# Earlier rotary-table computation and re-interleaved conv layer-norm, latent, key and value preparation in the middle of the trunk

A Trainium2 kernel in Tile, reviewed for correctness before it was run.

## The reference

~~~python
import jax, jax.numpy as jnp
from jax import lax
import numpy as np
D_MODEL = 1024
BATCH = 1
SEQ = 1024
DEPTH = 1
N_GROUPS = 4
GROUP_WIDTH = D_MODEL // N_GROUPS
D_MIX = N_GROUPS * GROUP_WIDTH
CONV_KERNEL = 31
MLA_HEADS = 4
MLA_NOPE = 64
MLA_ROPE = 32
MLA_V = GROUP_WIDTH // MLA_HEADS
MLA_Q_RANK = 192
MLA_KV_RANK = 128
ROPE_BASE = 10000.0
ATTN_BLOCK = 128
POOL_WINDOWS = (2, 4, 8, 16)
POOL_CH = GROUP_WIDTH // len(POOL_WINDOWS)
GMLP_HEADS = 4
GMLP_HEAD_DIM = GROUP_WIDTH // GMLP_HEADS
GMLP_CHUNK = 128
D_FF = 4 * D_MODEL
NORM_EPS = 1e-6
D_CONV_IN = 2 * GROUP_WIDTH
D_MLA_IN = MLA_Q_RANK + MLA_KV_RANK + MLA_ROPE
D_POOL_IN = GROUP_WIDTH
D_GMLP_IN = 2 * GROUP_WIDTH
D_IN = D_CONV_IN + D_MLA_IN + D_POOL_IN + D_GMLP_IN
kernel_name = "hybrid_parallel_head_group_trunk"
def rms_norm(x, g):
    xf = x.astype(jnp.float32)
    y = xf * lax.rsqrt(jnp.mean(xf * xf, axis=-1, keepdims=True) + NORM_EPS)
    return (y * g.astype(jnp.float32)).astype(x.dtype)
def layer_norm(x, g, b):
    xf = x.astype(jnp.float32)
    mu = jnp.mean(xf, axis=-1, keepdims=True)
    var = jnp.mean(jnp.square(xf - mu), axis=-1, keepdims=True)
    y = (xf - mu) * lax.rsqrt(var + NORM_EPS)
    return (y * g.astype(jnp.float32) + b.astype(jnp.float32)).astype(x.dtype)
def rope_tables(positions):
    inv_freq = ROPE_BASE ** (-jnp.arange(0, MLA_ROPE, 2, dtype=jnp.float32) / MLA_ROPE)
    ang = positions.astype(jnp.float32)[..., None] * inv_freq
    return jnp.cos(ang), jnp.sin(ang)
def apply_rope(x, cos, sin):
    xf = x.astype(jnp.float32)
    x1, x2 = jnp.split(xf, 2, axis=-1)
    return jnp.concatenate([x1 * cos - x2 * sin, x2 * cos + x1 * sin], axis=-1).astype(x.dtype)
def conv_module(z, dw_w, dw_b, ln_g, ln_b, pw_w):
    a, g = jnp.split(z, 2, axis=-1)
    y = a * jax.nn.sigmoid(g)
    y = lax.conv_general_dilated(
        y, dw_w[:, None, :], window_strides=(1,), padding=[(CONV_KERNEL - 1, 0)],
        dimension_numbers=('NWC', 'WIO', 'NWC'), feature_group_count=GROUP_WIDTH) + dw_b
    y = jax.nn.silu(layer_norm(y, ln_g, ln_b))
    return y @ pw_w
def causal_block_attention(q, k, v):
    b, s, h, dk = q.shape
    n_blk = s // ATTN_BLOCK
    scale = dk ** -0.5
    q_blocks = q.reshape(b, n_blk, ATTN_BLOCK, h, dk).transpose(1, 0, 2, 3, 4)
    key_pos = jnp.arange(s)
    def attend(args):
        q_blk, blk = args
        scores = jnp.einsum('bqhd,bkhd->bhqk', q_blk, k).astype(jnp.float32) * scale
        query_pos = blk * ATTN_BLOCK + jnp.arange(ATTN_BLOCK)
        mask = key_pos[None, :] <= query_pos[:, None]
        probs = jax.nn.softmax(jnp.where(mask, scores, -jnp.inf), axis=-1).astype(v.dtype)
        return jnp.einsum('bhqk,bkhd->bqhd', probs, v)
    out = lax.map(attend, (q_blocks, jnp.arange(n_blk)))
    return out.transpose(1, 0, 2, 3, 4).reshape(b, s, h, v.shape[-1])
def latent_attention(z, cos, sin, q_norm_g, w_uq, kv_norm_g, w_ukv):
    b, s, _ = z.shape
    c_q, c_kv, k_rope = jnp.split(z, (MLA_Q_RANK, MLA_Q_RANK + MLA_KV_RANK), axis=-1)
    q = (rms_norm(c_q, q_norm_g) @ w_uq).reshape(b, s, MLA_HEADS, MLA_NOPE + MLA_ROPE)
    kv = (rms_norm(c_kv, kv_norm_g) @ w_ukv).reshape(b, s, MLA_HEADS, MLA_NOPE + MLA_V)
    q_nope, q_rope = jnp.split(q, (MLA_NOPE,), axis=-1)
    k_nope, v = jnp.split(kv, (MLA_NOPE,), axis=-1)
    q_rope = apply_rope(q_rope, cos[:, :, None, :], sin[:, :, None, :])
    k_rope = apply_rope(k_rope, cos, sin)[:, :, None, :]
    q = jnp.concatenate([q_nope, q_rope], axis=-1)
    k = jnp.concatenate([k_nope, jnp.broadcast_to(k_rope, (b, s, MLA_HEADS, MLA_ROPE))], axis=-1)
    return causal_block_attention(q, k, v).reshape(b, s, MLA_HEADS * MLA_V)
def multiscale_pool(z, pool_w, pool_scale):
    b, s, c = z.shape
    zf = z.astype(jnp.float32)
    csum = jnp.concatenate([jnp.zeros((b, 1, c), jnp.float32), jnp.cumsum(zf, axis=1)], axis=1)
    t = jnp.arange(s)
    outs = []
    for g, w in enumerate(POOL_WINDOWS):
        sl = slice(g * POOL_CH, (g + 1) * POOL_CH)
        lo = jnp.maximum(t + 1 - w, 0)
        win_sum = csum[:, 1:, sl] - csum[:, lo, sl]
        count = jnp.minimum(t + 1, w).astype(jnp.float32)
        y = win_sum / count[None, :, None] - zf[..., sl]
        outs.append(jnp.einsum('bsc,cd->bsd', y, pool_w[g].astype(jnp.float32)))
    return (jnp.concatenate(outs, axis=-1) * pool_scale.astype(jnp.float32)).astype(z.dtype)
def spatial_gating(z, norm_g, ws, bs):
    b, s, _ = z.shape
    u, v = jnp.split(z, 2, axis=-1)
    v = rms_norm(v, norm_g).reshape(b, s // GMLP_CHUNK, GMLP_CHUNK, GMLP_HEADS, GMLP_HEAD_DIM)
    causal = jnp.tril(jnp.ones((GMLP_CHUNK, GMLP_CHUNK), dtype=ws.dtype))
    gate = jnp.einsum('hij,bnjhd->bnihd', ws * causal, v) + bs.T[None, None, :, :, None]
    return u * gate.reshape(b, s, GROUP_WIDTH)
def setup_inputs(seed: int = 0) -> dict:
    key = jax.random.key(seed)
    ks = jax.random.split(key, 24)
    def normal(k, shape, scale):
        return jax.random.normal(k, shape, jnp.float32) * scale
    def gain(k, shape):
        return 1.0 + normal(k, shape, 0.05)
    positions = (jnp.arange(SEQ, dtype=jnp.int32)[None, :]
                 + jax.random.randint(ks[1], (BATCH, 1), 0, 1024, dtype=jnp.int32))
    return {
        'x': normal(ks[0], (BATCH, SEQ, D_MODEL), 1.0),
        'positions': positions,
        'mix_norm_g': gain(ks[2], (DEPTH, D_MODEL)),
        'w_in': normal(ks[3], (DEPTH, D_MODEL, D_IN), D_MODEL ** -0.5),
        'conv_dw_w': normal(ks[4], (DEPTH, CONV_KERNEL, GROUP_WIDTH), CONV_KERNEL ** -0.5),
        'conv_dw_b': normal(ks[5], (DEPTH, GROUP_WIDTH), 0.02),
        'conv_ln_g': gain(ks[6], (DEPTH, GROUP_WIDTH)),
        'conv_ln_b': normal(ks[7], (DEPTH, GROUP_WIDTH), 0.02),
        'conv_pw_w': normal(ks[8], (DEPTH, GROUP_WIDTH, GROUP_WIDTH), GROUP_WIDTH ** -0.5),
        'mla_q_norm_g': gain(ks[9], (DEPTH, MLA_Q_RANK)),
        'mla_w_uq': normal(ks[10], (DEPTH, MLA_Q_RANK, MLA_HEADS * (MLA_NOPE + MLA_ROPE)), MLA_Q_RANK ** -0.5),
        'mla_kv_norm_g': gain(ks[11], (DEPTH, MLA_KV_RANK)),
        'mla_w_ukv': normal(ks[12], (DEPTH, MLA_KV_RANK, MLA_HEADS * (MLA_NOPE + MLA_V)), MLA_KV_RANK ** -0.5),
        'pool_w': normal(ks[13], (DEPTH, len(POOL_WINDOWS), POOL_CH, POOL_CH), POOL_CH ** -0.5),
        'pool_scale': gain(ks[14], (DEPTH, GROUP_WIDTH)),
        'gmlp_norm_g': gain(ks[15], (DEPTH, GROUP_WIDTH)),
        'gmlp_ws': normal(ks[16], (DEPTH, GMLP_HEADS, GMLP_CHUNK, GMLP_CHUNK), GMLP_CHUNK ** -0.5),
        'gmlp_bs': 1.0 + normal(ks[17], (DEPTH, GMLP_HEADS, GMLP_CHUNK), 0.1),
        'group_norm_g': gain(ks[18], (DEPTH, N_GROUPS, GROUP_WIDTH)),
        'w_out': normal(ks[19], (DEPTH, D_MIX, D_MODEL), D_MIX ** -0.5),
        'ffn_norm_g': gain(ks[20], (DEPTH, D_MODEL)),
        'w_ff1': normal(ks[21], (DEPTH, D_MODEL, D_FF), D_MODEL ** -0.5),
        'w_ff2': normal(ks[22], (DEPTH, D_FF, D_MODEL), D_FF ** -0.5),
        'final_norm_g': gain(ks[23], (D_MODEL,)),
    }
def reference(x, positions, mix_norm_g, w_in, conv_dw_w, conv_dw_b, conv_ln_g, conv_ln_b, conv_pw_w,
              mla_q_norm_g, mla_w_uq, mla_kv_norm_g, mla_w_ukv, pool_w, pool_scale,
              gmlp_norm_g, gmlp_ws, gmlp_bs, group_norm_g, w_out, ffn_norm_g, w_ff1, w_ff2,
              final_norm_g):
    cos, sin = rope_tables(positions)
    split_at = (D_CONV_IN, D_CONV_IN + D_MLA_IN, D_CONV_IN + D_MLA_IN + D_POOL_IN)
    h = x
    for l in range(DEPTH):
        z = rms_norm(h, mix_norm_g[l]) @ w_in[l]
        z_conv, z_mla, z_pool, z_gmlp = jnp.split(z, split_at, axis=-1)
        o_conv = conv_module(z_conv, conv_dw_w[l], conv_dw_b[l], conv_ln_g[l], conv_ln_b[l], conv_pw_w[l])
        o_mla = latent_attention(z_mla, cos, sin, mla_q_norm_g[l], mla_w_uq[l], mla_kv_norm_g[l], mla_w_ukv[l])
        o_pool = multiscale_pool(z_pool, pool_w[l], pool_scale[l])
        o_gmlp = spatial_gating(z_gmlp, gmlp_norm_g[l], gmlp_ws[l], gmlp_bs[l])
        mixed = jnp.concatenate([rms_norm(o_conv, group_norm_g[l, 0]), rms_norm(o_mla, group_norm_g[l, 1]),
                                 rms_norm(o_pool, group_norm_g[l, 2]), rms_norm(o_gmlp, group_norm_g[l, 3])],
                                axis=-1)
        h = h + mixed @ w_out[l]
        f = jnp.square(jax.nn.relu(rms_norm(h, ffn_norm_g[l]) @ w_ff1[l]))
        h = h + f @ w_ff2[l]
    return rms_norm(h, final_norm_g)
_drawn_inputs = setup_inputs
def setup_inputs(seed=0):
    import zlib
    import numpy as np
    out = dict(_drawn_inputs(seed))
    spreads = {}
    factors = {'conv_dw_b': 3.403,
     'conv_ln_b': 7.512,
     'mla_q_norm_g': 2.918,
     'pool_scale': 3.129,
     'gmlp_norm_g': 5.846}
    for name, (base, spread) in spreads.items():
        noise = np.random.default_rng([zlib.crc32(name.encode()), seed]).standard_normal(out[name].shape)
        drawn = base * np.exp(spread * noise) if base else spread * noise
        out[name] = __import__('jax').numpy.asarray(drawn.astype(out[name].dtype))
    for name, factor in factors.items():
        out[name] = (out[name] * factor).astype(out[name].dtype)
    return out
~~~

## The kernel before

This version passed the check below.

Parts that the change does not touch are left out, as marked.

~~~python
import math
import numpy as np
import concourse.bass as bass
from concourse import mybir
F32 = mybir.dt.float32
F32R = mybir.dt.float32r
BF16 = mybir.dt.bfloat16
I32 = mybir.dt.int32
AF = mybir.ActivationFunctionType
ALU = mybir.AluOpType
AX = mybir.AxisListType
P = 128
NW = 5
NRAW = 2
NB = 8
NM = 2
NWARM = 16
T = 1024
NT = T // P
D = 1024
KD = D // P
FF = 4096
NFT = FF // P
GW = 256
CK = 31
NH = 4
EPS = 1e-6
NEG = -(2.0 ** 100)
QK_SCALE = 96 ** -0.5
WINDOWS = (2, 4, 8, 16)
TWO_PI = 2.0 * math.pi
RED1 = 6.28125
RED2 = float(np.float32(round((TWO_PI - RED1) * 2 ** 21) / 2 ** 21))
RED3 = float(np.float32(TWO_PI - RED1 - RED2))
MAGIC = 1.5 * 2.0 ** 23
C_PS = 0
C_LNG = 2
C_LNB = 4
C_DWB = 6
C_QG0 = 8
C_G1 = 9
C_KVG = 10
C_GG = 11
C_BS = 19
C_INVF = 23
C_PHASE = 24
C_PHN = 25
C_SIGN = 26
C_INVW = 27
C_RC = 29
C_DWW = 61
C_MIXG = C_DWW + 2 * CK
C_FFNG = C_MIXG + KD
NCOL = C_FFNG + KD
def trunk_kernel(tc, a):
# ... lines 56 to 60 left out
    with (
        tc.tile_pool(name="sb", bufs=1) as sb,
        tc.tile_pool(name="ps", bufs=1, space=bass.MemoryType.PSUM) as ps,
        tc.tile_pool(name="hbm", bufs=1, space=bass.MemoryType.DRAM) as hbm,
    ):
        _trunk(tc, nc, act, dve, pool, pe, sb, ps, hbm, a)
def _trunk(tc, nc, act, dve, pool, pe, sb, ps, hbm, a):
    LO, HI = slice(0, 64), slice(64, 128)
    PASSES = ((0, 0), (0, 1), (1, 0))
    def const(shape, name, dt=F32):
        return sb.tile(shape, dt, tag=name, name=name)
    BUFS = {"A": 4, "H": 4, "B": NB, "O": 4, "P": 4, "K": 4, "V": 4, "Z": 4}
    def U(tag, name, shape, dt=F32):
        return sb.tile([P] + shape, dt, tag=tag, name=name, bufs=BUFS[tag])
# ... lines 75 to 82 left out
    def wslot(name):
        return sb.tile([P, 1024], F32R, tag="w", name=name, bufs=2 * NW)
    def M(name, shape):
        return sb.tile([P] + shape, F32, tag="M", name=name, bufs=NM)
    def N(name):
        return sb.tile([P, 512], F32, tag="N", name=name, bufs=1)
    def E(name):
        return sb.tile([P, 512], F32, tag="e", name=name, bufs=1)
    def small(n, name, bufs=2):
        return sb.tile([P, n], F32, tag=name, name=name, bufs=bufs)
    def X(name):
        return ps.tile([P, 1024], F32, tag="X", name=name, bufs=2)
    def W(name):
        return ps.tile([P, 512], F32, tag="W", name=name, bufs=2)
    def K(name):
        return ps.tile([P, 512], F32, tag="K", name=name, bufs=1)
    def O(name):
        return ps.tile([P, 512], F32, tag="O", name=name, bufs=1)
# ... lines 101 to 103 left out
    def split_scaled(h, l, src, col):
        act.activation(h, src, AF.Copy, scale=col)
        dve.scalar_tensor_tensor(l, src, col, h.bitcast(F32), ALU.mult, ALU.subtract)
    def load_raw(src, n, name):
        raw = sb.tile([P, 1024], F32, tag="raw", name=name, bufs=NRAW)
        nc.sync.dma_start(raw[:, :n], src)
        return raw
    def split_w(raw, n, name, col=None, sub=None):
        w = HL(name)
        if sub is not None and sub is not dve:
            if col is not None:
                act.activation(raw[:, :n], raw[:, :n], AF.Copy, scale=col)
            act.activation(w[:, 0, :n], raw[:, :n], AF.Copy)
            sub.tensor_sub(w[:, 1, :n], raw[:, :n], w[:, 0, :n].bitcast(F32))
# ... lines 118 to 124 left out
    def mm3(out, lhs, rhs, start, stop, more=False):
        for i, (x, y) in enumerate(PASSES):
            pe.matmul(out, lhs(x), rhs(y), start=start and i == 0, stop=stop and i == 2, skip_group_check=more)
    def power(out, ssq, n, name, scale, expo):
        ms = small(n, name + "_ms")
        pool.tensor_scalar(ms, ssq, scale, EPS, ALU.mult, ALU.add)
        pool.tensor_tensor(out, ms, expo[:, :n], ALU.pow)
    def rstd(ssq, n, name, scale=1.0):
        rs = small(n, name + "_rs")
        power(rs, ssq, n, name, scale, nhalf)
        return rs
    cols = const([P, NCOL], "cols")
    ident = const([P, P], "ident")
    identb = const([P, P], "identb", BF16)
    maskb = const([P, P], "maskb", BF16)
    rmat = const([P, P], "rmat", F32R)
    ones2 = const([P, 2], "ones2")
    nhalf = const([P, 8], "nhalf")
    lnhalf = const([P, 4], "lnhalf")
    gmg = N("gmg")[:, 0:GW]
    ssx = const([P, NT], "ssx")
    rx = const([P, NT], "rx")
    ssh = const([P, NT], "ssh")
    rs2 = const([P, NT], "rs2")
    epsr = const([P, NT], "epsr")
    pool.memset(nhalf, -0.5)
    dve.memset(ones2, 1.0)
# ... lines 152 to 161 left out
    xraw = {}
    def load_xT(hf, kk):
        xraw[hf, kk] = U("O", "xraw", [1024])
        nc.sync.dma_start(xraw[hf, kk], a["xT"][hf, kk])
    def split_xT(hf, kk):
        raw = xraw[hf, kk]
        xT[hf][kk] = pair("B", "xT%d%d" % (hf, kk), [2, 512])
        for j in range(2):
            split_scaled(xT[hf][kk][0][:, j, :], xT[hf][kk][1][:, j, :], raw[:, j * 512:(j + 1) * 512],
                         cols[:, C_MIXG + 2 * kk + j:C_MIXG + 2 * kk + j + 1])
    def xk(hf, k, y, lo=0, hi=512):
        return xT[hf][k // 2][y][:, k % 2, lo:hi]
    xin = []
    def load_x(t):
        xin.append(U("V", "xin", [D]))
        nc.sync.dma_start(xin[t], a["x"][t])
    def x_stats(hf, rb):
        for t in range(4 * hf, 4 * hf + 4):
            xi = xin[t]
            act.activation(xi, xi, AF.Square, accum_out=ssx[:, t:t + 1])
        sl = slice(4 * hf, 4 * hf + 4)
        power(rx[:, sl], ssx[:, sl], 4, "xs", 1.0 / D, nhalf)
        b = W("rbb")
        for j in range(4):
            pe.transpose(b[:, j * P:(j + 1) * P], rx[:, 4 * hf + j:4 * hf + j + 1].broadcast_to([P, P]), ident)
        act.activation(rb[:, hf * 512:(hf + 1) * 512], b, AF.Copy)
    def zmm(b, w, hf, ks=range(KD)):
        for k in ks:
            mm3(b, lambda x: w[:, x, k * P:(k + 1) * P], lambda y: xk(hf, k, y), k == 0, k == KD - 1)
    ycv = [None, None]
    acc = [None, None]
    def conv_gate(i, hf, ba, bg):
        sl = slice(hf * 512, (hf + 1) * 512)
        th = M("th", [512])
        dve.tensor_mul(th, bg, rb[:, sl])
        dve.scalar_tensor_tensor(ba, ba, 0.5, rb[:, sl], ALU.mult, ALU.mult)
        act.activation(th, th, AF.Tanh, scale=0.5)
        dve.scalar_tensor_tensor(ycv[i].rearrange("p c n -> p n c")[:, hf * 256:(hf + 1) * 256],
                                 th.rearrange("p (n c) -> p n c", c=2), 1.0,
                                 ba.rearrange("p (n c) -> p n c", c=2), ALU.add, ALU.mult)
    wraw, wcm = [], []
    for i in range(2):
        wraw.append(sb.tile([P, 1024], F32, tag="raw", name="wcm%d_raw" % i, bufs=NRAW))
        wcm.append(HL("wcm%d" % i))
    for kk in range(4):
        xraw[0, kk] = U("O", "xraw", [1024])
        for j in range(2):
            nc.sync.dma_start(xraw[0, kk][:, j * 512:(j + 1) * 512], a["xT"][0, kk][:, j * 512:(j + 1) * 512])
            sl = slice(kk * 256, (kk + 1) * 256)
            nc.sync.dma_start(wraw[j][:, sl], a["w_cm"][j][:, sl])
    b = X("zc")
    for kk in range(4):
        sl = slice(kk * 256, (kk + 1) * 256)
        xT[0][kk] = pair("AH"[kk // 2], "xT0%d" % kk, [2, 512])
        for j in range(2):
            split_scaled(xT[0][kk][0][:, j, :], xT[0][kk][1][:, j, :], xraw[0, kk][:, j * 512:(j + 1) * 512],
                         cols[:, C_MIXG + 2 * kk + j:C_MIXG + 2 * kk + j + 1])
            split(wcm[j][:, 0, sl], wcm[j][:, 1, sl], wraw[j][:, sl])
        for k in (2 * kk, 2 * kk + 1):
            for j in range(2):
                zmm(b[:, j * 512:(j + 1) * 512], wcm[j], 0, [k])
    wraw.append(U("K", "wcm2_raw", [1024]))
    nc.sync.dma_start(wraw[2], a["w_cm"][2])
    wraw.append(U("K", "wcm3_raw", [1024]))
    nc.sync.dma_start(wraw[3], a["w_cm"][3])
    for t in range(4):
        load_x(t)
    nc.sync.dma_start(ident, a["ident"])
    for kk in range(4):
        load_xT(1, kk)
    nc.sync.dma_start(gmg, a["gm_g"].partition_broadcast(P))
    for t in range(4, 8):
        load_x(t)
    for i in (2, 3):
        wcm.append(split_w(wraw[i], 1024, "wcm%d" % i))
    rb = U("P", "rb", [T])
    x_stats(0, rb)
    for kk in range(4):
        split_xT(1, kk)
    x_stats(1, rb)
    mload = load_raw(a["masks"], 256, "mload")
    act.activation(identb, ident, AF.Copy)
    act.activation(maskb, mload[:, 0:P], AF.Copy)
    act.activation(rmat, mload[:, P:2 * P], AF.Copy)
    dve.tensor_scalar(lnhalf, cols[:, C_LNG:C_LNG + 4], 0.5, None, ALU.mult)
    for i in range(2):
        ycv[i] = U("P", "ycv%d" % i, [2, 512])
        acc[i] = U("K", "acc%d" % i, [2, 512])
    conv_gate(0, 0, b[:, 0:512], b[:, 512:])
    for i, hf in ((1, 0), (0, 1), (1, 1)):
        if (i, hf) == (0, 1):
            ba, bg = K("zc"), O("zc")
        else:
            b = X("zc")
            ba, bg = b[:, 0:512], b[:, 512:]
        zmm(ba, wcm[2 * i], hf)
        zmm(bg, wcm[2 * i + 1], hf)
        conv_gate(i, hf, ba, bg)
    def tap(i, lag_):
        q = C_DWW + i * CK + CK - 1 - lag_
        return cols[:, q:q + 1]
    hsum = const([P, 2 * (CK // 2)], "hsum")
    def conv_sums():
        for i in range(2):
            q = C_DWW + i * CK + 1
            w = cols[:, q:q + CK - 1].rearrange("p (m c) -> p m c", c=2)
            dve.tensor_add(hsum[:, i * (CK // 2):(i + 1) * (CK // 2)], w[:, :, 0], w[:, :, 1])
    def chain(out, src, taps):
        for k, c in taps:
            dve.scalar_tensor_tensor(out[:, k:], src[:, 0:512 - k], c, out[:, k:], ALU.mult, ALU.add)
    def conv_even_odd(i):
        x0, x1 = ycv[i][:, 0], ycv[i][:, 1]
        y0, y1 = acc[i][:, 0], acc[i][:, 1]
        b = E("conv_b")
        act.activation(y0, x0, AF.Copy, scale=tap(i, 0))
        act.activation(b, x1, AF.Copy, scale=tap(i, 1))
        chain(y0, x0, [(k, tap(i, 2 * k)) for k in range(1, CK // 2 + 1)])
        chain(b, x1, [(k, tap(i, 2 * k + 1)) for k in range(1, CK // 2)])
        bias = cols[:, C_DWB + i:C_DWB + i + 1]
        dve.scalar_tensor_tensor(y1, y0, bias, b, ALU.subtract, ALU.add)
        dve.tensor_scalar(y0[:, 0:1], y0[:, 0:1], bias, None, ALU.add)
        dve.scalar_tensor_tensor(y0[:, 1:], y0[:, 1:], bias, b[:, 0:511], ALU.add, ALU.add)
        dve.tensor_add(x0, x0, x1)
        def both(k):
            m = (i + 1) * (CK // 2) - 1 - k
            return hsum[:, m:m + 1]
        dve.scalar_tensor_tensor(y1, x0, both(0), y1, ALU.mult, ALU.subtract)
        chain(y1, x0, [(k, both(k)) for k in range(1, CK // 2)] + [(CK // 2, tap(i, CK - 1))])
    zp = [None, None]
    for i in range(2):
        w = load_w(a["w_cm"][4 + i], 1024, "wp%d" % i)
        b = X("zp")
        for hf in range(2):
            zmm(b[:, hf * 512:(hf + 1) * 512], w, hf)
        zp[i] = U("K", "zp%d" % i, [T])
        dve.tensor_mul(zp[i], b, rb)
    def addsh(dst, src, sh, rows):
        pool.tensor_tensor(dst[rows, sh:], src[rows, sh:], src[rows, :T - sh], ALU.add)
        pool.tensor_scalar(dst[rows, :sh], src[rows, :sh], 1.0, 0.0, ALU.mult, ALU.add)
    def window_out(win, i):
        rc = small(16, "rc16", 1)
        dve.tensor_mul(rc, win[:, 0:16], cols[:, C_RC + 16 * i:C_RC + 16 * (i + 1)])
        dve.tensor_sub(rc, rc, zp[i][:, 0:16])
        dve.scalar_tensor_tensor(zp[i], win, cols[:, C_INVW + i:C_INVW + i + 1], zp[i], ALU.mult, ALU.subtract)
        dve.tensor_copy(zp[i][:, 0:16], rc)
    ALL = slice(0, P)
    wa_, wb_ = U("Z", "win_a", [T]), U("Z", "win_b", [T])
    addsh(wb_, zp[0], 1, LO)
    addsh(wa_, zp[0], 1, HI)
    addsh(wb_, wa_, 2, HI)
    window_out(wb_, 0)
    wa_, wb_, wc_ = U("Z", "win_a", [T]), U("Z", "win_b", [T]), U("Z", "win_c", [T])
    addsh(wc_, zp[1], 1, ALL)
    addsh(wb_, wc_, 2, ALL)
    addsh(wa_, wb_, 4, LO)
    addsh(wc_, wb_, 4, HI)
    addsh(wa_, wc_, 8, HI)
    window_out(wa_, 1)
    CS = const([P, T], "CS")
    posi, ang, kq = U("Z", "posi", [T], I32), U("Z", "ang", [T]), U("Z", "kq", [T])
    nc.sync.dma_start(posi, a["pos"].partition_broadcast(P))
    dve.tensor_copy(kq, posi)
    dve.tensor_scalar(ang, kq, cols[:, C_INVF:C_INVF + 1], None, ALU.mult)
    dve.tensor_scalar(kq, ang, 1.0 / TWO_PI, cols[:, C_PHN:C_PHN + 1], ALU.mult, ALU.add)
    dve.tensor_scalar(kq, kq, MAGIC, None, ALU.add)
    dve.tensor_scalar(kq, kq, MAGIC, None, ALU.subtract)
    for c in (RED1, RED2, RED3):
        dve.scalar_tensor_tensor(ang, kq, -c, ang, ALU.mult, ALU.add)
    dve.tensor_scalar(ang, ang, cols[:, C_PHASE:C_PHASE + 1], 3.1415925, ALU.add, ALU.min)
    dve.tensor_scalar(ang, ang, -3.1415925, None, ALU.max)
    act.activation(CS, ang, AF.Sin, scale=cols[:, C_SIGN:C_SIGN + 1])
    wz = {}
    def z_load(name, s):
        src, width = {"zgm": (a["w_gm"], 512), "zml": (a["w_ml"], 352)}[name]
        if name == "zml" and s > 1:
            raw = U("O", "zml_raw", [1024])
            nc.sync.dma_start(raw[:, :2 * width], src[s])
            wz[name, s] = split_w(raw, 2 * width, name + str(s))
        else:
            wz[name, s] = load_w(src[s], 2 * width, name + str(s))
    def z_mm(name, hf, jp):
        width, evac = {"zgm": (512, evac_gmlp), "zml": (352, evac_mla)}[name]
        b = X(name)
        for s in range(4):
            for j in range(2):
                lo = (2 * jp + j) * P
                for kk in range(2):
                    k = 2 * s + kk
                    mm3(b[:, j * 512:j * 512 + width], lambda x: xk(hf, k, x, lo, lo + P),
                        lambda y: wz[name, s][:, y, kk * width:(kk + 1) * width], k == 0, k == KD - 1)
        for j in range(2):
            evac(hf, 2 * jp + j, b[:, j * 512:(j + 1) * 512])
    ug, vg = [None, None], [None, None]
    def evac_gmlp(hf, j, b):
        t = 4 * hf + j
        if ug[hf] is None:
            ug[hf], vg[hf] = U("V", "ug%d" % hf, [4, GW]), U("V", "vg%d" % hf, [4, GW])
        ssq = small(1, "gssq")
        act.activation(ug[hf][:, j, :], b[:, 0:GW], AF.Copy, scale=rx[:, t:t + 1])
        act.activation(vg[hf][:, j, :], b[:, GW:2 * GW], AF.Copy, scale=rx[:, t:t + 1])
        act.activation(b[:, GW:2 * GW], b[:, GW:2 * GW], AF.Square, scale=rx[:, t:t + 1], accum_out=ssq)
        rs = rstd(ssq, 1, "gr", 1.0 / GW)
        v = vg[hf][:, j, :]
        dve.scalar_tensor_tensor(v, v, rs, gmg, ALU.mult, ALU.mult)
    zmla = [None] * 4
    def evac_mla(hf, j, b):
        t = 4 * hf + j
        if zmla[t // 2] is None:
            zmla[t // 2] = U("Z", "zmla%d" % (t // 2), [T])
        zt = zmla[t // 2]
        z, jk = zt[:, (j % 2) * 384:(j % 2 + 1) * 384], zt[:, 768:]
        ssq = small(2, "mssq")
        act.activation(z[:, 0:352], b[:, 0:352], AF.Copy, scale=rx[:, t:t + 1])
        act.activation(jk[:, 0:128], z[:, 0:128], AF.Square, scale=128 ** -0.5, accum_out=ssq[:, 0:1])
        act.activation(jk[:, 0:192], z[:, 128:320], AF.Square, scale=192 ** -0.5, accum_out=ssq[:, 1:2])
        pool.tensor_scalar(z[:, 352:368], z[:, 336:352], 1.0, 0.0, ALU.mult, ALU.add)
        pool.tensor_scalar(z[:, 368:384], z[:, 320:336], 1.0, 0.0, ALU.mult, ALU.add)
        rs = rstd(ssq, 2, "mr")
        dve.tensor_scalar(z[:, 0:128], z[:, 0:128], rs[:, 0:1], None, ALU.mult)
        dve.tensor_scalar(z[:, 128:320], z[:, 128:320], rs[:, 1:2], None, ALU.mult)
    wo = {}
    outs = {}
    h = [None] * NT
    def load_wo(grp, ct, sub):
        wo[grp, ct] = load_w(a["w_out"][grp * 2 + ct], 1024, "wo%d_%d" % (grp, ct),
                             cols[:, C_GG + grp * 2 + ct:C_GG + grp * 2 + ct + 1], sub)
    def load_h(t):
        h[t] = U("AH"[t // 4], "h%d" % t, [D])
        nc.sync.dma_start(h[t], a["x"][t])
    def col_rstd(b, ss, n, name):
        for j in range(n):
            pe.matmul(b[:, 2 * j:2 * j + 2], ss[:, j * P:(j + 1) * P], ones2, start=True, stop=True)
        ms = small(4, name + "_cm")
        dve.tensor_scalar(ms[:, :n], b[:, 0:2 * n].rearrange("p (n c) -> p n c", c=2)[:, :, 0],
                          1.0 / GW, EPS, ALU.mult, ALU.add)
        rs = small(4, name + "_cr")
        pool.tensor_tensor(rs[:, :n], ms[:, :n], nhalf[:, :n], ALU.pow)
        return rs
    def wo_acc(oT, rs, grp, t, name):
        b = X(name)
        for n in range(2):
            for ct in range(2):
                mm3(b[:, n * 512:(n + 1) * 512], lambda x: oT(ct, x, (t % 4) * P),
                    lambda y: wo[grp, ct][:, y, n * 512:(n + 1) * 512], ct == 0, ct == 1)
        dve.scalar_tensor_tensor(h[t], b, rs, h[t], ALU.mult, ALU.add)
    def wo_tile(grp, hf, j):
        oT, rs = outs[grp, hf]
        wo_acc(lambda ct, x, lo: oT[x][:, ct, lo:lo + P], rs[:, j:j + 1], grp, 4 * hf + j, "wo")
    def gmlp_chain(hf, wst):
        vs = pair("O", "gv", [4, GW])
        split(vs[0], vs[1], vg[hf])
        og = ug[hf]
        for hp in range(2):
# ... lines 415 to 420 left out
            for j in range(2):
                hd = 2 * hp + j
                og_h = og[:, :, hd * 64:(hd + 1) * 64]
                dve.scalar_tensor_tensor(og_h, b[:, j * GW:(j + 1) * GW].rearrange("p (n c) -> p n c", n=4),
                                         cols[:, C_BS + hd:C_BS + hd + 1], og_h, ALU.add, ALU.mult)
        oT = pair("OP"[hf], "oTg", [2, 512])
        for ct in range(2):
# ... lines 428 to 436 left out
    def cm_tail(banks, scale_col, oT, name):
        ss = U("VP"[scale_col is None], "ss", [2, 512])
        for ct in range(2):
            if scale_col is not None:
                c = scale_col(ct)
                split_scaled(oT[0][:, ct, :], oT[1][:, ct, :], banks[ct], c)
                act.activation(ss[:, ct, :], banks[ct], AF.Square, scale=c)
            else:
                split(oT[0][:, ct, :], oT[1][:, ct, :], banks[ct])
# ... lines 446 to 459 left out
    us = [None, None]
    def conv_ln(u):
        hf = u // 2
        b = K("lnb")
# ... lines 464 to 474 left out
        for j in range(2):
            dve.tensor_scalar(yn[:, j * GW:(j + 1) * GW], b[:, j * GW:(j + 1) * GW], mv[:, 2 * j:2 * j + 1],
                              rs[:, j:j + 1], ALU.subtract, ALU.mult)
        b = O("lnT")
        for ct in range(2):
# ... lines 480 to 483 left out
        for ct in range(2):
            act.activation(vh[:, ct, :].rearrange("p (n c) -> p c n", c=2),
                           b[:, ct * GW:(ct + 1) * GW].rearrange("p (c n) -> p c n", c=2), AF.Identity, scale=lnhalf[:, ct:ct + 1],
                           bias=lnhalf[:, 2 + ct:3 + ct])
        th = M("th2", [2, GW])
        act.activation(th, vh, AF.Tanh)
        dve.scalar_tensor_tensor(vh, th, 1.0, vh, ALU.add, ALU.mult)
        if u % 2 == 0:
            us[hf] = pair("BP"[hf], "us%d" % hf, [2, 512])
# ... lines 493 to 504 left out
    def latent_T(hf):
        sl = slice(hf * 512, (hf + 1) * 512)
        for blk in (0, 2, 1):
# ... lines 508 to 512 left out
            if blk == 2:
                tl = N("tl")
                dve.tensor_mul(tl[HI, :], b[HI, :], CS[HI, sl])
                split_scaled(c[LO, 0], c[LO, 1], b[LO, :], cols[LO, C_G1:C_G1 + 1])
                split(c[HI, 0], c[HI, 1], tl[HI, :])
# ... lines 518 to 532 left out
    qT = {}
    def v_prep(tp, bk):
        b = bk("vb")
        for j in range(2):
# ... lines 537 to 544 left out
    def rope_rows(hd):
        return (HI, LO)[hd % 2]
    def kr_prep(hf, bk):
        b = bk("krb")
        for y in range(2):
# ... lines 550 to 553 left out
    def kb_new(hf, hd):
        kb[hf][hd] = U("BK"[hf == 0], "kb%d%d" % (hf, hd), [2, 512], F32R)
        if hd > 1:
            r = rope_rows(hd)
            pool.tensor_scalar(kb[hf][hd][r], kb[hf][hd - 2][r].bitcast(F32), 1.0, 0.0, ALU.mult, ALU.add)
        return kb[hf][hd]
    def k_prep(pr, hf, bk):
# ... lines 561 to 566 left out
    def q_prep(hd, hf, bk):
# ... lines 568 to 573 left out
        r, n = rope_rows(hd), (LO, HI)[hd % 2]
        dve.scalar_tensor_tensor(tq[r, :], b[r, :], QK_SCALE, CS[r, hf * 512:(hf + 1) * 512], ALU.mult, ALU.mult)
        split_scaled(q[n, 0], q[n, 1], b[n, :], QK_SCALE)
        split(q[r, 0], q[r, 1], tq[r, :])
        qT[hd, hf] = q
    def score_mm(sb_, hd, qp, s):
# ... lines 580 to 582 left out
        for c0 in range(0, n, 512):
            w = min(512, max(n - c0, 256))
            kt = kb[c0 // 512][hd]
            last = n - c0 <= 512
# ... lines 587 to 614 left out
    def attend(hd, qp, pts):
# ... lines 616 to 618 left out
        for kp in range(nk // 2):
            b = W("ptb")
            diag = kp == nk // 2 - 1
            PT = U("Z", "PT", [2, 512], F32R)
# ... lines 623 to 655 left out
    def h_norm(t):
        jk = M("hjunk", [512]).bitcast(BF16)
        act.activation(jk, h[t], AF.Square, accum_out=ssh[:, t:t + 1])
        power(rs2[:, t:t + 1], ssh[:, t:t + 1], 1, "gr", 1.0 / D, nhalf)
        act.activation(h[t], h[t], AF.Copy, scale=rs2[:, t:t + 1])
    def att_h(t):
        att_tile(t)
        h_norm(t)
    KH = KD // 2
    NPAIR = NFT // 2
    NEARLY = 12
    AHEAD = 4
    NCH = 4
# ... lines 669 to 691 left out
    def hn_T1(j):
# ... lines 693 to 696 left out
        t2, t3 = rb2[:, 0], rb2[:, 1]
        act.activation(r22, b22, AF.Copy, scale=g22)
        b11 = hb["B11", j]
        dve.scalar_tensor_tensor(t1, b12, g12, high(b11), ALU.mult, ALU.subtract)
        dve.scalar_tensor_tensor(t3, b12, g12, r22, ALU.mult, ALU.subtract)
        dve.tensor_sub(t1, t1, low(b11))
        dve.tensor_sub(t2, r22, t1)
# ... lines 704 to 729 left out
    def spare(name):
        return sb.tile([P, 2, 512], F32, tag="CS", name=name, bufs=1)[:, 0]
    def dram(name, n, dt=F32):
        return hbm.tile([P, n], dt, tag=name, name=name, bufs=1)
# ... lines 734 to 785 left out
    def h_away():
        for t in range(4):
            nc.sync.dma_start(hs[t], h[4 + t])
    def h_back():
        for t in JS:
            h[4 + t] = U("P", "h_back", [D])
            nc.sync.dma_start(h[4 + t], hs[t])
    def f_store(p, q, f):
        pool.dma_start(fr[p][q // 2][:, (q % 2) * 512:(q % 2 + 1) * 512], f)
    def f_sum(p, q, b, s):
        dve.tensor_add(s, b, s)
        dve.scalar_tensor_tensor(s, s, 0.0, s, ALU.max, ALU.mult)
        f_store(p, q, s)
    def f_relu(p, q, b, f):
# ... lines 800 to 807 left out
    class Pair:
        def __init__(self, p):
            self.p = p
        def load(self, i, tag=None):
            t = U(tag, "w1_raw", [1024]) if tag else sb.tile([P, 1024], F32, tag="raw", name="w1_raw", bufs=NRAW)
            nc.sync.dma_start(t, a["w_ff1"][2 * self.p + i])
            for j in range(2):
                setattr(self, "a%d%d" % (i + 1, j + 1), t[:, j * 512:(j + 1) * 512])
# ... lines 816 to 820 left out
        def early(self):
# ... lines 822 to 834 left out
            def two_split():
                f_parts(p, 0, self.f, slot("fst") if p else
                        sb.tile([P, 2, 512], F32R, tag="CS", name="fst", bufs=1))
# ... lines 838 to 844 left out
        def load_m1(self):
            self.s1 = E("s1")
            nc.sync.dma_start(self.s1, m1[self.p])
        def sum1(self):
            dve.tensor_add(self.a21, self.a21, self.a22)
# ... lines 850 to 855 left out
        def steps(self):
            p, whole = self.p, self.p >= NEARLY
            S = {}
# ... lines 859 to 895 left out
    def add_h(t, n, b, lo=0, hi=512):
        hs = h[t][:, n * 512 + lo:n * 512 + hi]
        dve.scalar_tensor_tensor(hs, b, rs2[:, t:t + 1], hs, ALU.mult, ALU.add)
    JS = (0, 2, 1, 3)
    class Chunk:
        SPEC = {
# ... lines 902 to 906 left out
        def __init__(self, c):
# ... lines 908 to 910 left out
            def parts(q, tag):
                def one(i):
                    t = self.r[q, i] = unit(tag, "fop")
                    nc.sync.dma_start(t.rearrange("p x c -> p (x c)").bitcast(F32), fs[pp[i]][q])
                return one
            def whole(names, tag, src):
                def one(i):
                    t = U(tag, "raw_" + names[0], [2, 512])
                    nc.sync.dma_start(t.rearrange("p x c -> p (x c)"), src(pp[i]))
                    self.r[names[0], i], self.r[names[1], i] = t[:, 0], t[:, 1]
                return one
# ... lines 922 to 930 left out
        def sums(self, name, i):
# ... lines 932 to 934 left out
            elif name == "T2":
                if i % 2 == 0:
                    t = sb.tile([P, 2, 512], F32, tag="raw", name="t2", bufs=NRAW)
# ... lines 938 to 953 left out
        def steps(self, nxt, first):
            S = {}
# ... lines 956 to 1000 left out
    def final_tile(fop, wops):
# ... lines 1002 to 1005 left out
        for n, (lo, hi) in enumerate(pieces):
            if n:
# ... lines 1008 to 1013 left out
                final_out((2, 1)[n - 1])
            act.activation(jk[:, lo:hi], h[t][:, lo:hi], AF.Square, scale=D ** -0.5, accum_out=ssq[:, n:n + 1])
            if n == 1:
                pool.tensor_scalar(x[:, 0:1], ssq[:, 0:1], ssq[:, 1:2], epsr[:, t:t + 1], ALU.add, ALU.add)
        rs = small(1, "mr_rs")
        pool.tensor_scalar(x[:, 1:2], ssq[:, 2:3], x[:, 0:1], 1.0, ALU.add, ALU.mult)
        pool.tensor_tensor(rs, x[:, 1:2], nhalf[:, 0:1], ALU.pow)
        for lo, hi in pieces:
            dve.scalar_tensor_tensor(h[t][:, lo:hi], h[t][:, lo:hi], rs, fin["g"][:, lo:hi], ALU.mult, ALU.mult)
            nc.sync.dma_start(a["out"][t][:, lo:hi], h[t][:, lo:hi])
    fin = {}
    def load_gain():
        fin["g"] = sb.tile([P, D], F32, tag="CS", name="gain_fin", bufs=1)
        nc.sync.dma_start(fin["g"], a["fin_g"].partition_broadcast(P))
    def final_sum(t):
        jk = M("fjunk", [512]).bitcast(BF16)
        ssq = small(1, "mssq")
        act.activation(jk, h[t], AF.Square, scale=D ** -0.5, accum_out=ssq)
        ms, fin[t] = small(1, "mr_ms"), small(1, "fin_rs", 4)
        pool.tensor_scalar(ms, ssq, epsr[:, t:t + 1], 1.0, ALU.add, ALU.mult)
        pool.tensor_tensor(fin[t], ms, nhalf[:, 0:1], ALU.pow)
    def final_out(t, shared=False):
        if shared:
            act.activation(h[t], h[t], AF.Copy, scale=fin[t])
            pool.tensor_tensor(h[t], h[t], fin["g"], ALU.mult)
        else:
            dve.scalar_tensor_tensor(h[t], h[t], fin[t], fin["g"], ALU.mult, ALU.mult)
        nc.sync.dma_start(a["out"][t], h[t])
    wst = load_ws()
    pw = small_w(load_raw(a["pool_w"], 256, "pw_raw"), 256, "P", "pw")
    def gmlp(hf):
        outs[3, hf] = gmlp_chain(hf, wst)
    pts = {}
    load_h(3)
    load_h(7)
    with tc.high_priority(offset=300):
        z_load("zgm", 1)
    with tc.high_priority(offset=4000):
        z_load("zml", 1)
    z_load("zgm", 0)
    z_load("zgm", 2)
    with tc.high_priority(offset=4000):
        z_load("zgm", 3)
    z_mm("zgm", 0, 1)
    z_mm("zgm", 0, 0)
    z_mm("zgm", 1, 1)
    with tc.high_priority(offset=2000):
        z_load("zml", 0)
    load_h(1)
    with tc.high_priority(offset=2000):
        z_load("zml", 2)
    with tc.high_priority(offset=1000):
        load_h(2)
        load_h(0)
    load_h(6)
    with tc.high_priority(offset=300):
        load_wo(3, 0, dve)
    with tc.high_priority(offset=4000):
        z_load("zml", 3)
    with tc.high_priority(offset=1000):
        load_wo(3, 1, pool)
    z_mm("zgm", 1, 0)
    with tc.high_priority(offset=4000):
        z_mm("zml", 1, 1)
    gmlp(0)
    with tc.high_priority(offset=300):
        load_wo(2, 0, dve)
    with tc.high_priority(offset=300):
        wq = load_w(a["w_uq"], 1024, "wq", None, pool)
    with tc.high_priority(offset=2000):
        z_mm("zml", 0, 0)
    z_mm("zml", 0, 1)
    gmlp(1)
    with tc.high_priority(offset=1000):
        load_wo(2, 1, dve)
    z_mm("zml", 1, 0)
    outs[2, 0] = pool_chain(0, pw)
    with tc.high_priority(offset=300):
        wo_tile(3, 1, 3)
    wo_tile(3, 0, 2)
    wkv = load_w(a["w_ukv"], 512, "wkv", None, dve)
    conv_sums()
    for i in range(2):
        conv_even_odd(i)
    for u in range(3):
        conv_ln(u)
    with tc.high_priority(offset=300):
        wo_tile(3, 0, 3)
        wo_tile(3, 0, 1)
    latent_T(0)
    conv_ln(3)
    with tc.high_priority(offset=1000):
        cw = small_w(load_raw(a["conv_pw"], 512, "cw_raw"), 512, "K", "cw")
    kr_prep(0, K)
    with tc.high_priority(offset=300):
        load_h(4)
    outs[2, 1] = pool_chain(1, pw)
    wo_tile(3, 0, 0)
    load_h(5)
    load_wo(0, 1, pool)
    v_prep(1, K)
    wo_tile(3, 1, 1)
    with tc.high_priority(offset=300):
        wo_tile(2, 0, 2)
    k_prep(0, 0, K)
    with tc.high_priority(offset=2000):
        wo_tile(3, 1, 0)
    with tc.high_priority(offset=4000):
        wo_tile(2, 0, 3)
    latent_T(1)
    with tc.high_priority(offset=300):
        wo_tile(2, 1, 0)
    with tc.high_priority(offset=2000):
        wo_tile(3, 1, 2)
    with tc.high_priority(offset=4000):
        q_prep(0, 0, O)
    with tc.high_priority(offset=2000):
        load_wo(0, 0, dve)
    q_prep(1, 0, K)
    wo_tile(2, 1, 1)
    with tc.high_priority(offset=4000):
        wo_tile(2, 1, 3)
    with tc.high_priority(offset=300):
        wo_tile(2, 1, 2)
    outs[0, 0] = conv_out(0, cw)
    q_prep(2, 0, K)
    with tc.high_priority(offset=300):
        pts[0, 1] = scores(0, 1)
    v_prep(0, O)
    with tc.high_priority(offset=2000):
        outs[0, 1] = conv_out(1, cw)
    with tc.high_priority(offset=4000):
        q_prep(3, 0, K)
        wo_tile(2, 0, 1)
    with tc.high_priority(offset=300):
        attend(0, 1, pts[0, 1])
    pts[0, 0] = scores(0, 0)
    load_wo(1, 0, pool)
    with tc.high_priority(offset=1000):
        wo_tile(2, 0, 0)
    k_prep(1, 0, W)
    with tc.high_priority(offset=4000):
        load_wo(1, 1, dve)
        pts[1, 0] = scores(1, 0)
    q_prep(0, 1, K)
    attend(1, 0, pts[1, 0])
    with tc.high_priority(offset=2000):
        wo_tile(0, 0, 0)
    v_prep(3, W)
    with tc.high_priority(offset=300):
        attend(0, 0, pts[0, 0])
        pts[2, 1] = scores(2, 1)
    with tc.high_priority(offset=4000):
        wo_tile(0, 0, 1)
        v_prep(2, K)
    pts[1, 1] = scores(1, 1)
    with tc.high_priority(offset=2000):
        q_prep(1, 1, O)
        attend(1, 1, pts[1, 1])
        wo_tile(0, 0, 2)
    with tc.high_priority(offset=300):
        pts[2, 0] = scores(2, 0)
    with tc.high_priority(offset=1000):
        pts[3, 1] = scores(3, 1)
    with tc.high_priority(offset=2000):
        wo_tile(0, 0, 3)
    attend(2, 0, pts[2, 0])
    with tc.high_priority(offset=4000):
        wo_tile(0, 1, 2)
    pts[3, 0] = scores(3, 0)
    kr_prep(1, K)
    k_prep(0, 1, K)
    wo_tile(0, 1, 1)
    with tc.high_priority(offset=2000):
        attend(3, 0, pts[3, 0])
    wo_tile(0, 1, 0)
    attend(3, 1, pts[3, 1])
    attend(2, 1, pts[2, 1])
    att_rstd(0)
    q_prep(2, 1, W)
    with tc.high_priority(offset=2000):
        pts[0, 3] = scores(0, 3)
        pts[0, 2] = scores(0, 2)
    pts[1, 3] = scores(1, 3)
    with tc.high_priority(offset=2000):
# ... lines 1199 to 1300 left out
def _layout(i):
# ... lines 1302 to 1311 left out
    o["xT"] = f["x"][0].T.reshape(4, 2, P, 2, 512).transpose(3, 0, 2, 1, 4).reshape(2, 4, P, 1024)
    o["pos"] = f["positions"].reshape(T)
    o["w_cm"] = np.stack([cmt(lo) for lo in (0, 256, 128, 384, 864, 992)])
    ml = np.concatenate([w_in[:, 704:832], w_in[:, 512:704], w_in[:, 832:864]], axis=1)
# ... lines 1316 to 1364 left out
    cols[:, C_INVF] = np.tile(inv, 8)
    cols[:, C_SIGN] = 1.0
    for lo in (0, 64):
        cols[lo:lo + 32, C_PHASE] = math.pi / 2
        cols[lo:lo + 32, C_PHN] = 0.25
        cols[lo + 32:lo + 48, C_SIGN] = -1.0
    t = np.arange(16)
    for g, w in enumerate(WINDOWS):
# ... lines 1373 to 1380 left out
def kernel(**inputs):
# ... lines 1382 to 1388 left out
    for name, v in arrays.items():
        feeds["in_" + name] = v
        aps[name] = nc.dram_tensor("in_" + name, v.shape, mybir.dt.from_np(v.dtype), kind="ExternalInput").ap()
    aps["out"] = nc.dram_tensor("out_0", (NT, P, D), F32, kind="ExternalOutput").ap()
# ... lines 1393 to 1397 left out
~~~

## The change

The change builds the rotary cos/sin table `CS` right after the input statistics instead of after the pooling windows, so that its chain of vector operations and the `Sin` activation overlap with early matmul work. It also spreads the four `conv_ln` units among the output-projection tiles, the latent transpose and the second pooling chain, where they used to run almost together. `kr_prep(0, K)` and `v_prep(1, K)` move a little later to fit that order. The arithmetic is unchanged; the aim is a denser schedule.

~~~diff
--- before.py
+++ after.py
@@ -238,8 +238,21 @@
     x_stats(0, rb)
     for kk in range(4):
         split_xT(1, kk)
     x_stats(1, rb)
+    CS = const([P, T], "CS")
+    posi, ang, kq = U("Z", "posi", [T], I32), U("Z", "ang", [T]), U("Z", "kq", [T])
+    nc.sync.dma_start(posi, a["pos"].partition_broadcast(P))
+    dve.tensor_copy(kq, posi)
+    dve.tensor_scalar(ang, kq, cols[:, C_INVF:C_INVF + 1], None, ALU.mult)
+    dve.tensor_scalar(kq, ang, 1.0 / TWO_PI, cols[:, C_PHN:C_PHN + 1], ALU.mult, ALU.add)
+    dve.tensor_scalar(kq, kq, MAGIC, None, ALU.add)
+    dve.tensor_scalar(kq, kq, MAGIC, None, ALU.subtract)
+    for c in (RED1, RED2, RED3):
+        dve.scalar_tensor_tensor(ang, kq, -c, ang, ALU.mult, ALU.add)
+    dve.tensor_scalar(ang, ang, cols[:, C_PHASE:C_PHASE + 1], 3.1415925, ALU.add, ALU.min)
+    dve.tensor_scalar(ang, ang, -3.1415925, None, ALU.max)
+    act.activation(CS, ang, AF.Sin, scale=cols[:, C_SIGN:C_SIGN + 1])
     mload = load_raw(a["masks"], 256, "mload")
     act.activation(identb, ident, AF.Copy)
     act.activation(maskb, mload[:, 0:P], AF.Copy)
     act.activation(rmat, mload[:, P:2 * P], AF.Copy)
@@ -316,21 +329,8 @@
     addsh(wa_, wb_, 4, LO)
     addsh(wc_, wb_, 4, HI)
     addsh(wa_, wc_, 8, HI)
     window_out(wa_, 1)
-    CS = const([P, T], "CS")
-    posi, ang, kq = U("Z", "posi", [T], I32), U("Z", "ang", [T]), U("Z", "kq", [T])
-    nc.sync.dma_start(posi, a["pos"].partition_broadcast(P))
-    dve.tensor_copy(kq, posi)
-    dve.tensor_scalar(ang, kq, cols[:, C_INVF:C_INVF + 1], None, ALU.mult)
-    dve.tensor_scalar(kq, ang, 1.0 / TWO_PI, cols[:, C_PHN:C_PHN + 1], ALU.mult, ALU.add)
-    dve.tensor_scalar(kq, kq, MAGIC, None, ALU.add)
-    dve.tensor_scalar(kq, kq, MAGIC, None, ALU.subtract)
-    for c in (RED1, RED2, RED3):
-        dve.scalar_tensor_tensor(ang, kq, -c, ang, ALU.mult, ALU.add)
-    dve.tensor_scalar(ang, ang, cols[:, C_PHASE:C_PHASE + 1], 3.1415925, ALU.add, ALU.min)
-    dve.tensor_scalar(ang, ang, -3.1415925, None, ALU.max)
-    act.activation(CS, ang, AF.Sin, scale=cols[:, C_SIGN:C_SIGN + 1])
     wz = {}
     def z_load(name, s):
         src, width = {"zgm": (a["w_gm"], 512), "zml": (a["w_ml"], 352)}[name]
         if name == "zml" and s > 1:
@@ -1094,28 +1094,29 @@
     wkv = load_w(a["w_ukv"], 512, "wkv", None, dve)
     conv_sums()
     for i in range(2):
         conv_even_odd(i)
-    for u in range(3):
-        conv_ln(u)
     with tc.high_priority(offset=300):
         wo_tile(3, 0, 3)
         wo_tile(3, 0, 1)
+    conv_ln(0)
     latent_T(0)
-    conv_ln(3)
     with tc.high_priority(offset=1000):
         cw = small_w(load_raw(a["conv_pw"], 512, "cw_raw"), 512, "K", "cw")
-    kr_prep(0, K)
     with tc.high_priority(offset=300):
         load_h(4)
     outs[2, 1] = pool_chain(1, pw)
+    conv_ln(1)
     wo_tile(3, 0, 0)
     load_h(5)
     load_wo(0, 1, pool)
+    wo_tile(3, 1, 1)
+    conv_ln(2)
+    with tc.high_priority(offset=300):
+        wo_tile(2, 0, 2)
+    kr_prep(0, K)
     v_prep(1, K)
-    wo_tile(3, 1, 1)
-    with tc.high_priority(offset=300):
-        wo_tile(2, 0, 2)
+    conv_ln(3)
     k_prep(0, 0, K)
     with tc.high_priority(offset=2000):
         wo_tile(3, 1, 0)
     with tc.high_priority(offset=4000):
~~~

## The check

The check is the build for the chip, then a run in the instruction-level simulator with its race detector on. The run must end, and the outputs must be finite and agree with the reference within bounds. The ways it can end:

A. it passes
B. a data race: two accesses to the same memory (SBUF, PSUM or DRAM) that nothing orders, a PSUM bank conflict among them
C. a semaphore race: a wait that different increments can meet, or an increment or clear that is not ordered with a wait and can change what the wait sees
D. deadlock or hang: instructions wait on each other for ever, whether the build finds the cycle, the simulator stops, or the run times out
E. NaN or inf turns up in an output or on the way
F. wrong values: finite, but they differ from the reference by more than the check allows
G. a read of memory that was never written or still holds another tile's data, or an access out of bounds
H. the build refuses the kernel: no space, an operand or instruction that the hardware rules do not allow, or a check of the builder such as low-precision accumulation
I. the chip stops the program with an error

## The review, before the run

**Moved `CS` block.** It reads `cols`, which `split_scaled` already uses earlier, and `a["pos"]`. Its expressions are identical to before, and the `Sin` argument is still clamped to ±3.1415925. Safe.

**SBUF tag Z (4 slots).** The order becomes posi, kq, ang, then the win tiles, then zmla.
- `posi` is released after `tensor_copy`; `ang` and `kq` are released after short chains that need no later Z tile.
- `wb_` takes the fourth slot and `wa_` takes a freed one. Safe.

**Tag CS (1 slot).** The table is still the first tile of the tag; `fst`, `spare` and `gain_fin` come much later. Safe.

**Races, numerics and layout.** Tile generates every wait, and no operand, shape or dtype changes. `us[0]` is still made at `conv_ln(0)`, before its readers. `us[1]` now starts at `conv_ln(2)`, still before `conv_out(1, cw)`.

**SBUF tag K (4 slots) with PSUM tag K (1 slot).** This is the doubtful place.
- SBUF K is used by wcm2_raw and wcm3_raw (freed early), then zp0, zp1, acc0, acc1, cw and kb[0][0..3] (`"BK"[hf == 0]`).
- `acc` is created early but first written in `conv_even_odd`, after `zp`. When `conv_even_odd` ends, the four slots hold zp0, zp1, acc0 and acc1.
- zp0 and zp1 are released by `pool_chain(1, pw)`.
- Layer norm needs all 256 channels, so each `conv_ln(u)` transposes a slice of both acc tiles into `b = K("lnb")`. Both acc tiles therefore stay live until `conv_ln(3)` has written its bank.

Old order: `conv_ln(3)` came before `cw` and `kr_prep(0, K)`. The two acc slots went to cw and kb00, and kb01 took a zp slot once `pool_chain(1)` finished. `pool_chain(1)` evidently did not need PSUM K to release the zp tiles, because that version built.

New order: cw, `pool_chain(1)`, `conv_ln(1)`, `conv_ln(2)`, `kr_prep(0, K)`, `v_prep(1, K)`, `conv_ln(3)`.
- cw takes the first zp slot. It is one tile of 2×512 words and is held until `conv_out`.
- `kr_prep` evacuates `krb` into the rope rows of head 0 (HI) and head 1 (LO). The body is not shown. However, `kb_new` copies rope rows for `hd > 1` from `hd - 2`, so both kb00 and kb01 must be filled from `krb`.
- kb00 takes the second zp slot. kb01 needs a third, and acc0 and acc1 hold the other two until `conv_ln(3)`.

PSUM K is declared with `bufs=1`, and its tiles are first written in code order: krb, then vb from `v_prep(1, K)`, then lnb of `conv_ln(3)`. The bank holding krb is released only after kb01's split has read it. The cycle is:
- the kb01 write waits for an acc slot;
- the acc slot waits for the transposes of `conv_ln(3)`;
- those transposes wait for the K bank behind vb;
- vb waits for krb to be released;
- krb waits for the kb01 write.

`high_priority` cannot break this. It only pulls cw earlier, and order within a tag is fixed. Freeing zp does not help either: cw, kb00 and kb01 need three slots and only two come free before `conv_ln(3)`. Moving `kr_prep` after `conv_ln(3)`, or giving it another PSUM bank together with `v_prep`, would remove the cycle.

**Other tags.** P (`us[1]` against the ycv and oT pairs), M and N shift slightly. Their hidden bodies leave some uncertainty, and the failure they would add is also a slot deadlock.

The place that deserves the least trust is `kr_prep(0, K)` and `v_prep(1, K)` ahead of `conv_ln(3)`. The fault should appear when the schedule is built.

Chances: A 8%, B 1%, C 0.5%, D 87%, E 0.5%, F 1%, G 1%, H 1%, I 0%.

Forecast: D

## The result

The version deadlocked.

~~~text
DeadlockException: Deadlock detected!
Tile wo0_0h_2083 (needed by I-2085, InstActivation from kernel.py::105) is waiting for a slot of tag 'w' of pool 'sb' (bufs=10); all of that tag's slots are held by wkvh_1570, wkvl_1571, wo0_1h_1858, wo0_1l_1859, wo2_0h_1221, wo2_0l_1222, wo2_1h_1429, wo2_1l_1430, wqh_1227, wql_1228.
Tile wo1_1_raw_2375 (needed by I-2376, InstDMACopy from kernel.py::109) is waiting for a slot of tag 'raw' of pool 'sb' (bufs=2); all of that tag's slots are held by wo0_0_raw_2081, wo1_0_raw_2342.
Tile vb_1933 (needed by I-1934, InstMatmult from kernel.py::127) is waiting for a slot of tag 'K' of pool 'ps' (bufs=1); all of that tag's slots are held by krb_1924.
Tile kb01_1930 (needed by I-1931, InstActivation from kernel.py::102) is waiting for a slot of tag 'K' of pool 'sb' (bufs=4); all of that tag's slots are held by acc0_328, acc1_330, cw_1771, kb00_1927.
If the tiles on a line above must be live at the same time, raise bufs= for their tag or give some of them another tag.
  line 1394, in kernel: with _tile.TileContext(nc, schedule_with_timeline_sim=True) as tc:
~~~

## The repair

A later version passed the same check. Against the failing version:

~~~diff
--- before.py
+++ after.py
@@ -1094,34 +1094,34 @@
     wkv = load_w(a["w_ukv"], 512, "wkv", None, dve)
     conv_sums()
     for i in range(2):
         conv_even_odd(i)
     with tc.high_priority(offset=300):
         wo_tile(3, 0, 3)
         wo_tile(3, 0, 1)
     conv_ln(0)
     latent_T(0)
-    with tc.high_priority(offset=1000):
-        cw = small_w(load_raw(a["conv_pw"], 512, "cw_raw"), 512, "K", "cw")
     with tc.high_priority(offset=300):
         load_h(4)
     outs[2, 1] = pool_chain(1, pw)
     conv_ln(1)
     wo_tile(3, 0, 0)
     load_h(5)
     load_wo(0, 1, pool)
     wo_tile(3, 1, 1)
     conv_ln(2)
     with tc.high_priority(offset=300):
         wo_tile(2, 0, 2)
-    kr_prep(0, K)
     v_prep(1, K)
     conv_ln(3)
+    with tc.high_priority(offset=1000):
+        cw = small_w(load_raw(a["conv_pw"], 512, "cw_raw"), 512, "K", "cw")
+    kr_prep(0, K)
     k_prep(0, 0, K)
     with tc.high_priority(offset=2000):
         wo_tile(3, 1, 0)
     with tc.high_priority(offset=4000):
         wo_tile(2, 0, 3)
     latent_T(1)
     with tc.high_priority(offset=300):
         wo_tile(2, 1, 0)
     with tc.high_priority(offset=2000):
~~~

## Which parts matter

Each of these was run through the same check:

- only the part of the repair at lines 1116 to 1119 (from `kr_prep(0, K)`) of the failing version: passed the check

## Why

The fault is a slot cycle between two tags that share a letter: PSUM tag K with one buffer, and SBUF tag K with four. The new order `kr_prep(0, K)`, `v_prep(1, K)`, `conv_ln(3)` closes it.

**Code order in the failing version.** `conv_even_odd` writes the two `acc` tiles. `conv_ln(0)` follows, then `cw`, `outs[2, 1] = pool_chain(1, pw)`, `conv_ln(1)`, `conv_ln(2)`, `kr_prep(0, K)` (krb, kb00, kb01), `v_prep(1, K)` (vb) and last `conv_ln(3)` (`b = K("lnb")`).

**SBUF K.** After `conv_even_odd` the four slots hold zp0, zp1, acc0 and acc1. The zp pair is freed, and its two slots go to cw and kb00. kb01 is the third tile to ask. The message shows this: kb01 waits while the slots are held by `acc0_328, acc1_330, cw_1771, kb00_1927`. The first three `conv_ln` calls come earlier in the code, and their lnb tiles come before krb in the one-slot PSUM tag K, which krb already holds, so the reader left for `acc` is `conv_ln(3)`. The lines of `conv_ln` that read `acc` are left out, so this is inferred from the holders and the passing run.

**PSUM K.** krb, which is earlier, holds the only slot. The message says vb waits with the slot `held by krb_1924`. The lnb of `conv_ln(3)` is first written after vb, so it stands behind it.

**The cycle:**
- kb01's first write waits for an acc slot.
- acc waits for `conv_ln(3)`.
- `conv_ln(3)` waits for the PSUM K bank behind vb.
- vb waits for krb to be released.
- krb is not released while the blocked write of kb01, which fills kb01 from that bank, has not run.

**The other two lines of the message** look like backlog. Of the ten holders of tag `w`, the wkv pair feeds `v_prep` and the wq pair feeds `q_prep`, including `q_prep(1, 0, K)`. Both sit behind the same bank. `wo0_0_raw` keeps its `raw` slot because its split needs a `w` slot. What holds each `wo2` tile is not settled by the lines shown.

**The repair.** By count, `kr_prep(0, K)` placed after `conv_ln(3)` is what breaks the cycle. By then both acc tiles can be released, so kb00 and kb01 find slots. `v_prep(1, K)` stays ahead of `conv_ln(3)`, which is harmless because vb waits for no acc slot. The part at lines 1116 to 1119 alone passed, with every `bufs` count unchanged. This is a cure, because the circular need is gone.

Removing the early `cw` at lines 1103 and 1104 is therefore not required. The text does not say whether the passing part also carried the second `cw` inserted after `conv_ln(3)`. If it did, the first `cw` had no reader there. By count, with an early `cw` in one zp slot and `kr_prep` after `conv_ln(3)`, the other zp slot and the two acc slots are free for kb00 and kb01. Whether exactly that form was run is not shown.

Moving only `cw` behind `conv_ln(3)` would by count leave both zp slots for kb00 and kb01. That is not run.

The moved `CS` block is untouched by the repair, so it is not the fault. Of the spread `conv_ln` calls, the one in the cycle is `conv_ln(3)`, which the change put behind `kr_prep(0, K)`.

## On a chip

The build refuses the schedule, so nothing reaches a chip. If the same circular waits were written out as semaphores they would never be met; the page "Debugging Trainium Hangs" of the Trainium skill lists an unsatisfiable set of dependencies or semaphore waits among the causes of a kernel hang.

## The review in hindsight

The review was right, and its cycle matches the message: acc0, acc1, cw and kb00 hold SBUF K, kb01 waits, krb holds PSUM K, and vb waits.

The deciding step was "cw, kb00 and kb01 need three slots and only two come free before `conv_ln(3)`", combined with the one-slot order krb, vb, lnb in PSUM. It counted two pools together instead of one. It deduced that both kb00 and kb01 are filled in `kr_prep` from `kb_new`, which copies from `hd - 2` only for `hd > 1`. It also named the move that later passed.

One small point remains. The proposed second remedy, another bank for `kr_prep` "together with `v_prep`", asks for more than the cycle needs: by the cycle as listed, krb alone in another bank would let vb and lnb proceed. That is not run.

## What to carry to other kernels

When calls are reordered, list for each small tag the tiles in order of first write, and the last reader that frees each one. Then follow the waits across pools: a producer that holds a one-slot PSUM bank while its evacuation waits for an SBUF slot must not come before the call that frees that SBUF slot through the same bank. In a deadlock message with several lines, look for the lines whose holders and waiters close a loop; here a reorder that broke that loop made the build pass with no `bufs` raised.
